# A change to a kernel

A Trainium2 kernel in Tile for eight cores. Each change is traced through the code before it is run; then its result is given, and at the end why.

## The inputs

From the reference program:

~~~python
D_MODEL = 1024
BATCH = 1
SEQ = 1024
DEPTH = 1
ATT_HEADS = 8
ATT_HEAD_DIM = 64
ATT_WIDTH = ATT_HEADS * ATT_HEAD_DIM
Q_BLOCK = 128
FORGET_BIAS_CENTER = 2.0
GM_GROUPS = 4
GM_GROUP_DIM = 128
GM_WIDTH = GM_GROUPS * GM_GROUP_DIM
GM_CHUNK = 128
PEER_HEADS = 8
PEER_KEY_DIM = 256
PEER_HALF = PEER_KEY_DIM // 2
N_KEYS = 128
N_EXPERTS = N_KEYS * N_KEYS
PEER_TOPK = 16
PEER_TOK_BLOCK = 128
IN_COLS = 3 * ATT_WIDTH + ATT_HEADS + 2 * GM_WIDTH + 2 * D_MODEL
SPLIT_POINTS = (ATT_WIDTH, 2 * ATT_WIDTH, 3 * ATT_WIDTH, 3 * ATT_WIDTH + ATT_HEADS,
                3 * ATT_WIDTH + ATT_HEADS + 2 * GM_WIDTH,
                3 * ATT_WIDTH + ATT_HEADS + 2 * GM_WIDTH + D_MODEL)
EPS = 1e-6
kernel_name = "fox_gmlp_peer_adaln_hybrid"
_drawn_inputs = setup_float32
def setup_float32(seed: int = 0) -> dict:
    key = jax.random.key(0)
    ks = jax.random.split(key, 20)
    nrm = jax.random.normal
    L, D = DEPTH, D_MODEL
    return {
        "x": nrm(ks[0], (BATCH, SEQ, D), jnp.float32),
        "c": nrm(ks[1], (BATCH, D), jnp.float32),
        "w_mod": nrm(ks[2], (L, D, 6 * D), jnp.float32) * (0.5 * D ** -0.5),
        "b_mod": nrm(ks[3], (L, 6 * D), jnp.float32) * 0.02,
        "norm1_g": 1.0 + 0.05 * nrm(ks[4], (L, D), jnp.float32),
        "w_in": nrm(ks[5], (L, D, IN_COLS), jnp.float32) * D ** -0.5,
        "b_forget": FORGET_BIAS_CENTER + 0.5 * nrm(ks[6], (L, ATT_HEADS), jnp.float32),
        "ln_v_g": 1.0 + 0.05 * nrm(ks[7], (L, GM_WIDTH), jnp.float32),
        "w_spatial": nrm(ks[8], (L, GM_GROUPS, GM_CHUNK, GM_CHUNK), jnp.float32) * GM_CHUNK ** -0.5,
        "b_spatial": 1.0 + 0.1 * nrm(ks[9], (L, GM_GROUPS, GM_CHUNK), jnp.float32),
        "w_branch_a": nrm(ks[10], (L, ATT_WIDTH, D), jnp.float32) * ATT_WIDTH ** -0.5,
        "w_branch_b": nrm(ks[11], (L, GM_WIDTH, D), jnp.float32) * GM_WIDTH ** -0.5,
        "w_out": nrm(ks[12], (L, D, D), jnp.float32) * D ** -0.5,
        "norm2_g": 1.0 + 0.05 * nrm(ks[13], (L, D), jnp.float32),
        "w_query": nrm(ks[14], (L, D, PEER_HEADS * PEER_KEY_DIM), jnp.float32) * D ** -0.5,
        "sub_keys": nrm(ks[15], (L, PEER_HEADS, 2, N_KEYS, PEER_HALF), jnp.float32) * PEER_HALF ** -0.5,
        "expert_u": nrm(ks[16], (L, N_EXPERTS, D), jnp.float32) * D ** -0.5,
        "expert_v": nrm(ks[17], (L, N_EXPERTS, D), jnp.float32) * PEER_HEADS ** -0.5,
        "final_g": 1.0 + 0.05 * nrm(ks[18], (D,), jnp.float32),
    }
def setup_float32(seed=0):
    import zlib
    import numpy as np
    out = dict(_drawn_inputs(seed))
    spreads = {}
    factors = {'b_mod': 3.358,
     'norm1_g': 4.522,
     'b_forget': 2.716,
     'ln_v_g': 8.0,
     'b_spatial': 4.318,
     'norm2_g': 14.066}
    for name, (base, spread) in spreads.items():
        noise = np.random.default_rng([zlib.crc32(name.encode()), seed]).standard_normal(out[name].shape)
        drawn = base * np.exp(spread * noise) if base else spread * noise
        out[name] = __import__('jax').numpy.asarray(drawn.astype(out[name].dtype))
    for name, factor in factors.items():
        out[name] = (out[name] * factor).astype(out[name].dtype)
    return out
def setup_inputs():
    return {k: jnp.asarray(v).astype(jnp.bfloat16) for k, v in setup_float32(0).items()}
~~~

## The kernel

This version passes the check below.

~~~python
from contextlib import ExitStack
import numpy as np
import ml_dtypes
import concourse.bass as bass
from concourse import mybir
AF = mybir.ActivationFunctionType
OP = mybir.AluOpType
AX = mybir.AxisListType
F32 = mybir.dt.float32
BF16 = mybir.dt.bfloat16
I32 = mybir.dt.int32
U16 = mybir.dt.uint16
PS = bass.MemoryType.PSUM
GROUPS = [list(range(8))]
EPS = 1e-6
CORES = ("core_a", "core_b", "hbm")
TC = 16
def input_shard_spec():
    return {
        "b_forget": (None, CORES),
        "expert_u": (None, CORES, None),
        "expert_v": (None, CORES, None),
    }
def _consts():
    bf = ml_dtypes.bfloat16
    ident = np.eye(128, dtype=np.float32)
    tri = np.triu(np.ones((128, 128), np.float32))
    neg = np.where(np.arange(128)[None, :] > np.arange(128)[:, None], -1e30, 0.0).astype(np.float32)
    mask = np.zeros((112, 8), np.float32)
    for r in range(24):
        mask[64 + r, r % 8] = 1.0
    for r in range(16):
        mask[96 + r, r % 8] = 1.0
    iota = np.tile(np.arange(128, dtype=np.int32), (128, 1))
    iob = np.repeat(np.arange(128, dtype=np.float32), TC)[None, :]
    return dict(
        identb=ident.astype(bf), identf=ident, tri=tri, neg=neg.astype(bf), negt=neg.T.astype(bf),
        mask=mask, iota=iota, iob=iob.astype(bf),
    )
def kernel(tc, ins, outs):
    nc = tc.nc
    out = outs[0]
    V, A, T, G, S = nc.vector, nc.scalar, nc.tensor, nc.gpsimd, nc.sync
    KB = 1024
    pid = nc.sync.partition_id()
    cd = {k: nc.inline_tensor(np.ascontiguousarray(v), name="k_" + k) for k, v in _consts().items()}
    with (
        tc.tile_pool(name="m", bufs=1) as m,
        tc.tile_pool(name="sm", bufs=1) as sm,
        tc.tile_pool(name="psum", bufs=1, space=PS) as psum,
    ):
        def at(kb, shape, dt, name, bufs=1):
            return m.tile(shape, dt, name=name, tag=name, offset=int(kb * KB), bufs=bufs)
        def ps1(shape, dt=F32, name="ps1"):
            return psum.tile(shape, dt, name=name, tag="b1", bufs=4)
        def ps2(shape, dt=F32, name="ps2"):
            return psum.tile(shape, dt, name=name, tag="b2", bufs=2)
        identb = sm.tile([128, 128], BF16, name="identb")
        identf = sm.tile([128, 128], F32, name="identf")
        iota = sm.tile([128, 128], I32, name="iota")
        mod_cols = sm.tile([128, 16], F32, name="mod_cols")
        ng = sm.tile([128, 72], BF16, name="ng")
        mhalf = sm.tile([128, 1], F32, name="mhalf")
        epst = sm.tile([128, 1], F32, name="epst")
        c_sb = sm.tile([128, 8], BF16, name="c_sb")
        bfor = sm.tile([128, 1], BF16, name="bfor")
        mask8 = sm.tile([112, 8], F32, name="mask8")
        tiles = (tc, ins, out, nc, pid, cd, at, ps1, ps2, m, sm)
        with tc.manual_schedule():
            _body(*tiles, identb, identf, iota, mod_cols, ng, mhalf, epst, c_sb, bfor, mask8)
def _body(tc, ins, out, nc, pid, cd, at, ps1, ps2, m, sm, identb, identf, iota, mod_cols, ng, mhalf, epst, c_sb, bfor,
          mask8):
    V, A, T, G, S = nc.vector, nc.scalar, nc.tensor, nc.gpsimd, nc.sync
    KB = 1024
    A.preload_act_table_set("natural_log_exp_and_others")
    S.dma_start(out=c_sb[:], in_=ins["c"][0, :].rearrange("(p k) -> p k", p=128))
    wmd = ins["w_mod"][0].rearrange("(p k) m -> p k m", p=128)
    w_mod1 = at(90, [128, 8, 256], BF16, "w_mod1")
    for k in range(0, 8, 4):
        S.dma_start(out=w_mod1[:, k:k + 4], in_=wmd[:, k:k + 4, bass.ds(pid * 256, 256)])
    S.dma_start(out=identb[:], in_=cd["identb"][:, :])
    ngr = at(59.5, [72, 128], BF16, "ngr")
    for w, g in enumerate((ins["norm1_g"][0, :], ins["norm2_g"][0, :], ins["final_g"][:])):
        S.dma_start(out=ngr[w * 8:w * 8 + 8, :], in_=g.rearrange("(k p) -> k p", p=128))
    S.dma_start(out=ngr[24:72, :], in_=ins["b_mod"][0, :].rearrange("(k p) -> k p", p=128))
    def ring(name):
        return m.tile([128, 1024], BF16, name=name, tag="ring", offset=122 * KB, bufs=8)
    xs = []
    wall = at(146, [128, 8, 577], BF16, "wall")
    w_in = ins["w_in"][0].rearrange("(k p) c -> p k c", p=128)
    def xload(b):
        xt = ring("xt")
        S.dma_start(out=xt[:], in_=ins["x"][0, b * 128:(b + 1) * 128, :])
        xs.append(xt)
    def wload(c0, c1, src):
        S.dma_start(out=wall[:, :, c0:c1], in_=w_in[:, :, bass.ds(src, c1 - c0)])
    for b in range(4):
        xload(b)
    wload(128, 192, pid * 64 + 1024)
    wload(192, 193, pid + 1536)
    wload(0, 64, pid * 64)
    wload(64, 128, pid * 64 + 512)
    for b in range(4, 8):
        xload(b)
    wload(193, 321, pid * 128 + 1544)
    A.dma_start(out=bfor[:], in_=ins["b_forget"][0:1, 0:1].broadcast_to([128, 1]))
    A.dma_start(out=identf[:], in_=cd["identf"][:, :])
    tri = at(6, [128, 128], F32, "tri")
    neg = at(4, [128, 128], BF16, "neg")
    negt = at(4.25, [128, 128], BF16, "negt")
    lng = at(6.5, [128, 512], BF16, "lng")
    wsp = at(7.5, [128, 4, 128], BF16, "wsp")
    bsp = at(8.5, [128, 4, 128], BF16, "bsp")
    S.dma_start(out=mask8[:], in_=cd["mask"][:, :])
    S.dma_start(out=tri[:], in_=cd["tri"][:, :])
    S.dma_start(out=neg[:], in_=cd["neg"][:, :])
    S.dma_start(out=negt[:], in_=cd["negt"][:, :])
    wload(321, 449, pid * 128 + 2568)
    wload(449, 577, pid * 128 + 3592)
    w_mod2 = at(106, [128, 8, 512], BF16, "w_mod2")
    S.dma_start(out=w_mod2[:], in_=wmd[:, :, bass.ds(pid * 512 + 2048, 512)])
    S.dma_start(out=wsp[:], in_=ins["w_spatial"][0].rearrange("g t s -> t g s"))
    S.dma_start(out=lng[:], in_=ins["ln_v_g"][0:1, :].broadcast_to([128, 512]))
    S.dma_start(out=bsp[:], in_=ins["b_spatial"][0:1].broadcast_to([128, 4, 128]))
    V.memset(mhalf[:], -0.5)
    V.memset(epst[:], EPS)
    qT = at(186.5, [112, 1024], BF16, "qT")
    kT = at(188.5, [112, 1024], BF16, "kT")
    vb = at(199.75, [128, 8, 65], BF16, "vb")
    one = sm.tile([128, 128], F32, name="one")
    lf = sm.tile([128, 9], F32, name="lf")
    cp = sm.tile([128, 88], BF16, name="cp")
    mp = sm.tile([128, 112], BF16, name="mp")
    G.memset(qT[64:96, :], -1.0)
    G.memset(kT[64:96, :], 0.0)
    G.memset(kT[96:112, :], 1.0)
    G.memset(vb[:, :, 64:65], 1.0)
    V.memset(one[:], 1.0)
    V.memset(lf[:, 0:1], 0.0)
    V.memset(cp[:], 0.0)
    V.memset(mp[:], 0.0)
    sc = sm.tile([128, 8], F32, name="sc")
    sil = sm.tile([128, 8], BF16, name="sil")
    A.activation(sc[:], c_sb[:], AF.Exp, scale=-1.0)
    V.tensor_scalar(sc[:], sc[:], 1.0, None, OP.add)
    V.reciprocal(sc[:], sc[:])
    V.tensor_tensor(sil[:], sc[:], c_sb[:], OP.mult)
    def modmm(n, w, cc, raw, sem):
        pm = ps1([128, n], name="pm")
        for j in range(n):
            for k in range(8):
                T.matmul(pm[:, j:j + 1], w[:, k, j * 128:(j + 1) * 128], sil[:, k:k + 1], start=k == 0, stop=k == 7)
        mine = sm.tile([128, n], F32, name="mine%d" % n)
        V.tensor_copy(mine[:], pm[:])
        inc = cc.remote_dma_broadcast_einops(raw[:], mine[:], remote_sem=sem, repeat="R p f -> S p R f")
        cc.wait_inc(sem, inc, acquire=[raw[:]])
    raw1, raw2 = [sm.tile([128, 8, n], F32, name="raw%d" % n) for n in (2, 4)]
    with tc.collective(replica_groups=GROUPS, shared_outs=[raw1[:]], sems=1) as cc:
        modmm(2, w_mod1, cc, raw1, cc.sems[0])
    mod2 = sm.tile([128, 32], F32, name="mod2")
    xT = at(74, [128, 8, 1024], BF16, "xT")
    ssq = sm.tile([128, 8], F32, name="ssq")
    rst = sm.tile([128, 8], F32, name="rst")
    a1 = sm.tile([128, 8], F32, name="a1")
    a2 = sm.tile([128, 8], F32, name="a2")
    shb = sm.tile([128, 8, 2], BF16, name="shb")
    wm = at(155.25, [128, 8, 577], BF16, "wm")
    def xtr(b):
        junk = at(190.5, [128, 1024], BF16, "junk")
        A.activation(junk[:], xs[b][:], AF.Square, accum_out=ssq[:, b:b + 1])
        pt = ps1([128, 8, 128], BF16, name="pt")
        for k in range(8):
            T.transpose(pt[:, k, :], xs[b][:, k * 128:(k + 1) * 128], identb[:])
        return pt
    def xev(b, pt):
        V.tensor_copy(xT[:, :, b * 128:(b + 1) * 128], pt[:])
    for b in range(4):
        xev(b, xtr(b))
    png = ps1([128, 72], BF16, name="png")
    T.transpose(png[:], ngr[:], identb[0:72, 0:72])
    V.tensor_copy(ng[:], png[:])
    V.tensor_tensor(mod_cols[:], raw1[:].rearrange("p r j -> p (r j)"), ng[:, 24:40], OP.add)
    V.scalar_tensor_tensor(a1[:], mod_cols[:, 8:16], 1.0, ng[:, 0:8], OP.add, OP.mult)
    V.tensor_copy(shb[:, :, 0], mod_cols[:, 0:8])
    V.tensor_tensor(shb[:, :, 1], mod_cols[:, 0:8], shb[:, :, 0], OP.subtract)
    for k in range(8):
        V.tensor_scalar(wm[:, k, 0:193], wall[:, k, 0:193], a1[:, k:k + 1], None, OP.mult)
    pwarm = ps1([128, 128], name="pwarm")
    for _ in range(16):
        T.matmul(pwarm[:], identb[:], identb[:], start=True, stop=True)
    pbv = ps1([128, 65], name="pbv")
    for k in range(8):
        for w in range(2):
            T.matmul(pbv[:], shb[:, k, w:w + 1].broadcast_to([128, 128]), wall[:, k, 128:193],
                     start=k + w == 0, stop=k + w == 8)
    pbq = ps1([128, 2], name="pbq")
    for k in range(8):
        T.matmul(pbq[:], wall[:, k, 0:128], shb[:, k, :], start=k == 0, stop=k == 7)
    vbias = sm.tile([128, 65], F32, name="vbias")
    biasq = sm.tile([128, 1], F32, name="biasq")
    bias3 = sm.tile([128, 3], F32, name="bias3")
    bq8 = sm.tile([128, 1], F32, name="bq8")
    fbias = sm.tile([128, 1], F32, name="fbias")
    pv = ps2([128, 8, 128], name="pv")
    def vmm_(b):
        for k in range(8):
            T.matmul(pv[:, b, 0:65], xT[:, k, b * 128:(b + 1) * 128], wm[:, k, 128:193], start=k == 0, stop=k == 7)
    pqs = []
    def qkmm(h, k0=0, k1=8):
        if k0 == 0:
            pqs.append(ps1([128, 512], name="pq"))
        for k in range(k0, k1):
            T.matmul(pqs[h][:], wm[:, k, 0:128], xT[:, k, h * 512:(h + 1) * 512], start=k == 0, stop=k == 7)
    pt = xtr(4)
    V.tensor_copy(vbias[:], pbv[:])
    V.tensor_reduce(biasq[:], pbq[:], AX.X, OP.add)
    xev(4, pt)
    V.tensor_tensor(fbias[:], vbias[:, 64:65], bfor[:], OP.add)
    V.tensor_scalar(bq8[:], biasq[:], 0.125, None, OP.mult)
    for b in range(2):
        vmm_(b)
    xev(5, xtr(5))
    for b in range(2, 4):
        vmm_(b)
    xev(6, xtr(6))
    vmm_(4)
    vmm_(5)
    xev(7, xtr(7))
    A.activation(rst[:], ssq[:], AF.Ln, scale=1.0 / 1024, bias=epst[:])
    A.activation(rst[:], rst[:], AF.Exp, scale=-0.5)
    vmm_(6)
    vmm_(7)
    rhl = sm.tile([128, 8, 2], BF16, name="rhl")
    V.tensor_copy(rhl[:, :, 0], rst[:])
    V.tensor_tensor(rhl[:, :, 1], rst[:], rhl[:, :, 0], OP.subtract)
    for k in range(3):
        A.activation(wm[:, k, 193:321], wall[:, k, 193:321], AF.Copy, scale=a1[:, k:k + 1])
    for k in range(8):
        G.tensor_scalar(wm[:, k, 321:577], wall[:, k, 321:577], a1[:, k:k + 1], None, OP.mult)
    keysT = at(0, [128, 16, 128], BF16, "keysT")
    def keys_tr(l8):
        pk = ps2([128, 8, 128], BF16, name="pk")
        for n in range(8):
            T.transpose(pk[:, n, :], kn[:, l8 * 8 + n, :], identb[:])
        A.copy(keysT[:].rearrange("d l (a j) -> d j l a", j=16)[:, l8 * 8:l8 * 8 + 8],
               pk[:].rearrange("d j (l a) -> d j l a", a=8))
    uT = at(10, [128, 8, 2048], BF16, "uT")
    uns = {}
    def uload(e):
        uns[e] = ring("un")
        return S.dma_start(out=uns[e][:], in_=ins["expert_u"][0, e * 128:(e + 1) * 128, :])
    def after(late, early):
        tc.add_manual_dep(late.ins, early.ins.name, mybir.DependencyInfo(
            mybir.DependencyClass.Sync, mybir.DependencyReason.DATA), reason="issue order of loads and exchanges")
    def utr(e, eng, big=False):
        pu = (ps2 if big else ps1)([128, 8, 128], BF16, name="pu")
        for k in range(8):
            T.transpose(pu[:, k, :], uns[e][:, k * 128:(k + 1) * 128], identb[:])
        if eng is A:
            A.copy(uT[:, :, e * 128:(e + 1) * 128], pu[:])
        elif eng is V:
            V.tensor_copy(uT[:, :, e * 128:(e + 1) * 128], pu[:])
        else:
            return pu
    kn = at(98, [128, 16, 128], BF16, "kn")
    S.dma_start(out=kn[:], in_=ins["sub_keys"][0].rearrange("h p (a j) d -> (h p a) j d", j=16))
    for e in range(8):
        uload(e)
    wb = at(138, [128, 4, 1024], BF16, "wb")
    S.dma_start(out=wb[:], in_=ins["w_branch_b"][0].rearrange("(k p) m -> p k m", p=128))
    wa = at(90, [128, 4, 1024], BF16, "wa")
    S.dma_start(out=wa[:], in_=ins["w_branch_a"][0].rearrange("(k p) m -> p k m", p=128))
    x_own = at(180.5, [128, 1024], BF16, "x_own")
    S.dma_start(out=x_own[:], in_=ins["x"][0, bass.ds(pid * 128, 128), :])
    wo = at(106, [128, 8, 1024], BF16, "wo")
    wod = ins["w_out"][0].rearrange("(k p) m -> p k m", p=128)
    S.dma_start(out=wo[:, 0:4], in_=wod[:, 0:4])
    S.dma_start(out=wo[:, 4:8], in_=wod[:, 4:8])
    prb = ps2([128, 8, 128], name="prb")
    for b in range(8):
        for w in range(2):
            T.matmul(prb[:, b, :], rhl[:, b, w:w + 1].broadcast_to([128, 128]), identb[:], start=w == 0, stop=w == 1)
    rb = at(182.5, [128, 1024], F32, "rb")
    qkmm(0, 0, 4)
    vt = at(195, [128, 8, 65], F32, "vt")
    fl = sm.tile([128, 8], F32, name="fl")
    nab = sm.tile([128, 8], F32, name="nab")
    lex = sm.tile([128, 8], F32, name="lex")
    V.tensor_tensor(fl[:], pv[:, :, 64], rst[:], OP.mult)
    V.tensor_scalar(fl[:], fl[:], fbias[:], None, OP.add)
    V.scalar_tensor_tensor(nab[:], fl[:], -1.0, fl[:], OP.mult, OP.min)
    A.activation(nab[:], nab[:], AF.Exp)
    A.activation(nab[:], nab[:], AF.Ln, bias=1.0)
    A.copy(rb[:].rearrange("p (b t) -> p b t", b=8), prb[:])
    for k in range(3, 8):
        A.activation(wm[:, k, 193:321], wall[:, k, 193:321], AF.Copy, scale=a1[:, k:k + 1])
    V.tensor_tensor(vt[:], pv[:, :, 0:65], rst[:].unsqueeze(2).broadcast_to([128, 8, 65]), OP.mult)
    V.scalar_tensor_tensor(lf[:, 1:9], fl[:], 0.0, nab[:], OP.min, OP.subtract)
    V.tensor_tensor_scan(lex[:], one[:, 0:8], lf[:, 0:8], 0.0, OP.mult, OP.add)
    V.tensor_tensor(vb[:, :, 0:64], vt[:, :, 0:64], vbias[:, 0:64].unsqueeze(1).broadcast_to([128, 8, 64]), OP.add)
    pc = ps1([128, 8], name="pc")
    T.matmul(pc[:], tri[:], lf[:, 1:9], start=True, stop=False)
    T.matmul(pc[:], one[:], lex[:], start=False, stop=True)
    qkmm(0, 4)
    qkmm(1, 0, 3)
    def qk_evac(h):
        hs = slice(h * 512, (h + 1) * 512)
        qk = at(170.5, [128, 512], F32, "qk", bufs=2)
        V.tensor_tensor(qk[:], pqs[h][:], rb[:, hs], OP.mult)
        A.activation(qT[0:64, hs], qk[0:64, :], AF.Identity, scale=0.125, bias=bq8[0:64, :])
        A.activation(kT[0:64, hs], qk[64:128, :], AF.Identity, bias=biasq[64:128, :])
    zs = at(164.5, [128, 8, 128], BF16, "zs")
    zgs = [at(166.5 + 2 * n, [128, 8, 128], BF16, "zg%d" % n) for n in range(2)]
    def zmm(n, h, pz=None):
        ks = range(8) if pz is None else range(4, 8)
        if pz == "first":
            ks = range(4)
        if pz in (None, "first"):
            pz = ps1([128, 512], name="pz")
        for k in ks:
            T.matmul(pz[:], wm[:, k, 193 + n * 128:321 + n * 128], xT[:, k, h * 512:(h + 1) * 512],
                     start=k == 0, stop=k == 7)
        return pz
    zts = {}
    def zcopy(h, pz):
        zts[h] = at(66 + 2 * h, [128, 512], F32, "zt0%d" % h)
        A.copy(zts[h][:], pz[:])
    def zevac(n, h, pz):
        zt = at(70, [128, 512], F32, "zt", bufs=2)
        V.tensor_tensor(zt[:], pz[:], rb[:, h * 512:(h + 1) * 512], OP.mult)
        return A.activation(zgs[n - 1][:, h * 4:(h + 1) * 4, :], zt[:].rearrange("p (b t) -> p b t", b=4), AF.Identity,
                     bias=bias3[:, n:n + 1])
    r1 = sm.tile([128, 8], F32, name="r1")
    r2 = sm.tile([128, 8], F32, name="r2")
    V.tensor_copy(cp[:, 64:72], pc[:])
    V.tensor_tensor(r1[:], pc[:], cp[:, 64:72], OP.subtract)
    V.tensor_copy(cp[:, 72:80], r1[:])
    V.tensor_tensor(r2[:], r1[:], cp[:, 72:80], OP.subtract)
    V.tensor_copy(cp[:, 80:88], r2[:])
    qk_evac(0)
    pct = ps1([88, 128], BF16, name="pct")
    T.transpose(pct[:], cp[:], identb[:])
    qkmm(1, 3)
    def cumrows(hf):
        ms = slice(4 * hf, 4 * hf + 4)
        V.tensor_tensor(kT[64:88, hf * 512:(hf + 1) * 512].rearrange("p (b k) -> p b k", b=4),
                        pct[64:88, :].unsqueeze(1).broadcast_to([24, 4, 128]),
                        mask8[64:88, ms].unsqueeze(2).broadcast_to([24, 4, 128]), OP.mult)
    cumrows(0)
    qk_evac(1)
    cumrows(1)
    mxs = sm.tile([128, 8], F32, name="mxs")
    mres = sm.tile([128, 8], F32, name="mres")
    pT = at(190.5, [128, 36, 128], BF16, "pT")
    off = {}
    o = 0
    for hf in range(2):
        for j in range(4 * hf + 4):
            off[hf, j] = o
            o += hf * 4 + 4 - max(j, hf * 4)
    def smm(i):
        n = (i + 1) * 128
        sp = ps2([128, 1024], name="sp")
        for c0 in range(0, n, 512):
            c1 = min(n, c0 + 512)
            last = c1 == n
            T.matmul(sp[:, c0:c1], qT[0:88, i * 128:n], kT[0:88, c0:c1], start=True, stop=not last)
            if last:
                T.matmul(sp[:, i * 128:n], identb[:], neg[:], start=False, stop=True)
        return sp
    def smx(i, sp):
        V.tensor_reduce(mxs[:, i:i + 1], sp[:, 0:(i + 1) * 128], AX.X, OP.max, negate=True)
    def mparts(hf):
        ms = slice(4 * hf, 4 * hf + 4)
        V.tensor_copy(mp[:, 96 + 4 * hf:100 + 4 * hf], mxs[:, ms])
        V.tensor_tensor(mres[:, ms], mxs[:, ms], mp[:, 96 + 4 * hf:100 + 4 * hf], OP.subtract)
        V.tensor_copy(mp[:, 104 + 4 * hf:108 + 4 * hf], mres[:, ms])
        pmt = ps1([112, 128], BF16, name="pmt")
        T.transpose(pmt[:], mp[:], identb[:])
        return pmt
    def mrows(hf, pmt):
        V.tensor_tensor(qT[96:112, hf * 512:hf * 512 + 512].rearrange("p (b k) -> p b k", b=4),
                        pmt[96:112, :].unsqueeze(1).broadcast_to([16, 4, 128]),
                        mask8[96:112, 4 * hf:4 * hf + 4].unsqueeze(2).broadcast_to([16, 4, 128]), OP.mult)
    def pexp(hf, j):
        q0 = max(j * 128, hf * 512)
        n = hf * 512 + 512 - q0
        st_ = ps1([128, 512], name="st_")
        diag = j >= 4 * hf
        T.matmul(st_[:, 0:n], kT[:, j * 128:(j + 1) * 128], qT[:, q0:q0 + n], start=True, stop=not diag)
        if diag:
            T.matmul(st_[:, 0:128], identb[:], negt[:], start=False, stop=True)
        o = off[hf, j]
        A.activation(pT[:, o:o + n // 128, :], st_[:, 0:n].rearrange("p (b q) -> p b q", q=128), AF.Exp)
    yT = at(151, [128, 1024], BF16, "yT")
    def pvy(hf):
        py = ps1([128, 4, 128], name="py")
        for i in range(4 * hf, 4 * hf + 4):
            for j in range(i + 1):
                T.matmul(py[:, i % 4, 0:65], pT[:, off[hf, j] + i - max(j, 4 * hf), :], vb[:, j, :],
                         start=j == 0, stop=j == i)
        return py
    def yout(hf, py):
        rs = sm.tile([128, 4], F32, name="rs", tag="rs", bufs=2)
        ysc = at(153, [128, 4, 2, 64], BF16, "ysc", bufs=2)
        V.reciprocal(rs[:], py[:, :, 64])
        V.tensor_tensor(ysc[:], py[:, :, 0:64].unsqueeze(2).broadcast_to([128, 4, 2, 64]),
                        rs[:].unsqueeze(2).unsqueeze(3).broadcast_to([128, 4, 2, 64]), OP.mult)
        pyt = ps1([128, 4, 128], BF16, name="pyt")
        for i in range(4):
            T.transpose(pyt[:, i, :], ysc[:, i].rearrange("t w d -> t (w d)"), identb[:])
        return V.tensor_copy(yT[:, hf * 512:(hf + 1) * 512].rearrange("p (b q) -> p b q", b=4), pyt[:])
    zr = at(170.5, [128, 8, 128], BF16, "zr")
    zgr = [at(172.5 + 2 * n, [128, 8, 128], BF16, "zgr%d" % n) for n in range(2)]
    ya = at(102, [128, 8, 128], BF16, "ya")
    yp = at(104, [128, 4, 128], BF16, "yp")
    A.preload_act_table_set("exp_and_others")
    exchanges = ExitStack()
    cc = exchanges.enter_context(tc.collective(
        replica_groups=GROUPS, shared_outs=[t[:] for t in (zr, ya, zgr[0], zgr[1], raw2)], sems=5))
    sps = [smm(0), smm(1)]
    pbc = ps1([128, 3, 2], name="pbc")
    for n, c0 in enumerate((193, 321, 449)):
        for k in range(8):
            T.matmul(pbc[:, n, :], wall[:, k, c0:c0 + 128], shb[:, k, :], start=k == 0, stop=k == 7)
    smx(0, sps[0])
    sp2 = smm(2)
    smx(1, sps[1])
    sp3 = smm(3)
    smx(2, sp2)
    sp4 = smm(4)
    smx(3, sp3)
    sp5 = smm(5)
    pmt = mparts(0)
    pz00 = zmm(0, 0, "first")
    smx(4, sp4)
    mrows(0, pmt)
    smx(5, sp5)
    smx(6, smm(6))
    for j in range(4):
        pexp(0, j)
    smx(7, smm(7))
    zcopy(0, zmm(0, 0, pz00))
    pyA = pvy(0)
    pmt = mparts(1)
    mrows(1, pmt)
    modmm(4, w_mod2, cc, raw2, cc.sems[4])
    for j in range(6):
        pexp(1, j)
    pz01 = zmm(0, 1, "first")
    for j in range(6, 8):
        pexp(1, j)
    yout(0, pyA)
    pyB = pvy(1)
    pus = [utr(0, None, True)]
    zcopy(1, zmm(0, 1, pz01))
    y_done = yout(1, pyB)
    pus.append(utr(1, None, True))
    for h in range(2):
        V.tensor_tensor(zts[h][:], zts[h][:], rb[:, h * 512:(h + 1) * 512], OP.mult)
    V.tensor_reduce(bias3[:], pbc[:], AX.X, OP.add)
    for h in range(2):
        A.activation(zs[:, h * 4:(h + 1) * 4, :], zts[h][:].rearrange("p (b t) -> p b t", b=4), AF.Gelu_apprx_tanh,
                     bias=bias3[:, 0:1])
    g1row = at(176.5, [128, 1024], F32, "g1row")
    for e in range(8, 10):
        d = uload(e)
        if e == 8:
            after(d, y_done)
    wqs = []
    wqd = ins["w_query"][0].rearrange("(k p) m -> p k m", p=128)
    def wqload(n):
        w = at(42 + 8 * n, [128, 8, 512], BF16, "wq%d" % n)
        wqs.append(w)
        return [S.dma_start(out=w[:, k:k + 4], in_=wqd[:, k:k + 4, n * 512:(n + 1) * 512]) for k in (0, 4)]
    rv = sm.tile([128, 1], F32, name="rv")
    st = sm.tile([128, 6], F32, name="st")
    mv = sm.tile([128, 2], F32, name="mv")
    vl = at(146, [128, 512], F32, "vl")
    vl2 = at(148, [128, 512], BF16, "vl2")
    wsT = at(105, [128, 4, 128], BF16, "wsT")
    a2a = "R p (S f) -> S p R f"
    inc1 = cc.remote_dma_broadcast_einops(ya[:], yT[:], remote_sem=cc.sems[1], rearrange=a2a)
    inc0 = cc.remote_dma_broadcast_einops(
        zr[:], zs[:].rearrange("p r t -> p (r t)"), remote_sem=cc.sems[0], rearrange=a2a)
    cc.wait_inc(cc.sems[0], inc0, acquire=[zr[:]])
    g0_done = zevac(1, 0, zmm(1, 0))
    after(wqload(0)[0], g0_done)
    for e in range(2):
        V.tensor_copy(uT[:, :, e * 128:(e + 1) * 128], pus[e][:])
    pw = ps1([128, 4, 128], BF16, name="pw")
    for g in range(4):
        T.transpose(pw[:, g, :], wsp[:, g, :], identb[:])
    V.tensor_tensor(wsT[:], pw[:], tri[:].unsqueeze(1).broadcast_to([128, 4, 128]), OP.mult)
    zevac(1, 1, zmm(1, 1))
    inc2 = cc.remote_dma_broadcast_einops(
        zgr[0][:], zgs[0][:].rearrange("p r t -> p (r t)"), remote_sem=cc.sems[2], rearrange=a2a)
    V.tensor_tensor(mod2[:], raw2[:].rearrange("p r j -> p (r j)"), ng[:, 40:72], OP.add)
    V.scalar_tensor_tensor(a2[:], mod2[:, 16:24], 1.0, ng[:, 8:16], OP.add, OP.mult)
    pz20 = zmm(2, 0)
    mdram = nc.dram_tensor("mod_scratch", [8, 128], F32)
    grow = at(50, [8, 128], F32, "grow")
    pg = ps1([8, 128], name="pg")
    T.transpose(pg[:], mod2[:, 0:8], identf[:])
    A.activation(grow[:], pg[:], AF.Copy, scale=0.5)
    S.dma_start(out=mdram[:, :], in_=grow[:])
    S.dma_start(out=g1row[:], in_=mdram[:, :].rearrange("r f -> (r f)").unsqueeze(0).broadcast_to([128, 1024]))
    pvv = ps1([128, 4, 128], BF16, name="pvv")
    for g in range(4):
        T.transpose(pvv[:, g, :], zr[:, 4 + g, :], identb[:])
    V.bn_stats(st[:], pvv[:].rearrange("p g t -> p (g t)"))
    V.bn_aggr(mv[:], st[:])
    V.tensor_scalar(rv[:], mv[:, 1:2], EPS, None, OP.add)
    G.tensor_tensor(rv[:], rv[:], mhalf[:], OP.pow)
    cc.wait_inc(cc.sems[1], inc1, acquire=[ya[:]])
    for w in range(2):
        V.tensor_copy(yp[64 * w:64 * w + 64], ya[64 * w:64 * w + 64].rearrange("p (n w) t -> p n w t", w=2)[:, :, w, :])
    zevac(2, 0, pz20)
    V.tensor_scalar(vl[:], pvv[:].rearrange("p g t -> p (g t)"), mv[:, 0:1], rv[:], OP.subtract, OP.mult)
    V.tensor_tensor(vl2[:], vl[:], lng[:], OP.mult)
    g_done = zevac(2, 1, zmm(2, 1))
    inc3 = cc.remote_dma_broadcast_einops(
        zgr[1][:], zgs[1][:].rearrange("p r t -> p (r t)"), remote_sem=cc.sems[3], rearrange=a2a)
    cc.wait_inc(cc.sems[2], inc2, acquire=[zgr[0][:]])
    cc.wait_inc(cc.sems[3], inc3, acquire=[zgr[1][:]])
    exchanges.close()
    after(wqload(1)[1], g_done)
    wqload(2)
    wqload(3)
    gts = [at(160.5 + 4 * n, [128, 8, 128], F32, "gt%d" % n) for n in range(2)]
    for n in range(2):
        A.activation(gts[n][:], zgr[n][:], AF.Tanh, scale=0.5)
    pmx = ps1([128, 4, 128], name="pmx")
    for g in range(4):
        T.matmul(pmx[:, g, :], vl2[:, g * 128:(g + 1) * 128], wsT[:, g, :], start=True, stop=True)
    ybf = at(158.5, [128, 4, 128], F32, "ybf")
    ybT = at(149, [128, 4, 128], BF16, "ybT")
    V.tensor_tensor(ybf[:], pmx[:], bsp[:], OP.add)
    V.tensor_tensor(ybT[:], ybf[:], zr[:, 0:4, :], OP.mult)
    ma = at(186.5, [128, 8, 128], F32, "ma")
    mb = at(182.5, [128, 8, 128], F32, "mb")
    mgT = at(190.5, [128, 8, 128], BF16, "mgT")
    pa = ps2([128, 8, 128], name="pa")
    for n in range(8):
        for k in range(4):
            T.matmul(pa[:, n, :], wa[:, k, n * 128:(n + 1) * 128], yp[:, k, :], start=k == 0, stop=k == 3)
    pbs = [ps1([128, 4, 128], name="pb") for _ in range(2)]
    for n in range(8):
        for k in range(4):
            T.matmul(pbs[n // 4][:, n % 4, :], wb[:, k, n * 128:(n + 1) * 128], ybT[:, k, :], start=k == 0, stop=k == 3)
    V.scalar_tensor_tensor(ma[:], gts[0][:], 1.0, pa[:], OP.add, OP.mult)
    for h in range(2):
        n = slice(4 * h, 4 * h + 4)
        V.scalar_tensor_tensor(mb[:, n], gts[1][:, n, :], 1.0, pbs[h][:], OP.add, OP.mult)
        V.tensor_tensor(mgT[:, n], ma[:, n], mb[:, n], OP.add)
    utr(2, A, True)
    utr(3, A, True)
    h2T = at(4, [128, 8, 128], BF16, "h2T")
    x1 = at(6, [128, 1024], F32, "x1")
    ss2 = sm.tile([128, 2], F32, name="ss2")
    rs2 = sm.tile([128, 1], F32, name="rs2")
    t1 = at(192.5, [128, 1024], F32, "t1")
    pos = [ps1([128, 512], name="po") for _ in range(2)]
    for k0 in (0, 4):
        for h in range(2):
            for k in range(k0, k0 + 4):
                T.matmul(pos[h][:], mgT[:, k, :], wo[:, k, h * 512:(h + 1) * 512], start=k == 0, stop=k == 7)
    for h in range(2):
        hs = slice(h * 512, (h + 1) * 512)
        V.tensor_tensor(t1[:, hs], pos[h][:], g1row[:, hs], OP.mult)
        V.tensor_tensor(x1[:, hs], t1[:, hs], x_own[:, hs], OP.add)
        jk = at(164.5, [128, 512], BF16, "jk")
        A.activation(jk[:], x1[:, hs], AF.Square, accum_out=ss2[:, h:h + 1])
    keys_tr(0)
    keys_tr(1)
    pus = [utr(e, None) for e in (4, 5)]
    S.dma_start(out=iota[:], in_=cd["iota"][:, :])
    iob = at(186.5, [128, 128, TC], BF16, "iob")
    S.dma_start(out=iob[:].rearrange("p i t -> p (i t)"), in_=cd["iob"][0:1, :].broadcast_to([128, 128 * TC]))
    V.tensor_tensor(rs2[:], ss2[:, 0:1], ss2[:, 1:2], OP.add)
    V.tensor_scalar(rs2[:], rs2[:], 1.0 / 1024, EPS, OP.mult, OP.add)
    G.tensor_tensor(rs2[:], rs2[:], mhalf[:], OP.pow)
    V.tensor_copy(uT[:, :, 4 * 128:5 * 128], pus[0][:])
    xn2 = at(197, [128, 1024], BF16, "xn2")
    V.tensor_scalar(xn2[:], x1[:], rs2[:], None, OP.mult)
    phs = [ps1([128, 4, 128], BF16, name="ph") for _ in range(2)]
    for k in range(8):
        T.transpose(phs[k // 4][:, k % 4, :], xn2[:, k * 128:(k + 1) * 128], identb[:])
    for k in range(4):
        V.tensor_scalar(h2T[:, k, :], phs[0][:, k, :], a2[:, k:k + 1], mod2[:, 8 + k:9 + k], OP.mult, OP.add)
    for k in range(4, 8):
        h2_done = A.activation(h2T[:, k, :], phs[1][:, k - 4, :], AF.Identity, scale=a2[:, k:k + 1],
                               bias=mod2[:, 8 + k:9 + k])
    A.copy(uT[:, :, 5 * 128:6 * 128], pus[1][:])
    for e in range(10, 14):
        d = uload(e)
        if e == 10:
            after(d, h2_done)
    h2all = at(74, [128, 8, 8, 128], BF16, "h2all")
    with tc.collective(replica_groups=GROUPS, shared_outs=[h2all[:]], sems=1) as cc:
        inc = cc.remote_dma_broadcast_einops(
            h2all[:].rearrange("p r k t -> p r (k t)"), h2T[:].rearrange("p k t -> p (k t)"),
            remote_sem=cc.sems[0], repeat="R p f -> S p R f")
        cc.wait_inc(cc.sems[0], inc, acquire=[h2all[:]])
    acts = [at(90 + 16 * ch, [128, 16, 8, 64], BF16, "act%d" % ch) for ch in range(2)]
    units = [(e, ch) for ch in range(2) for e in range(16)]
    def unit(n):
        for e, ch in units[:n]:
            cs = slice(ch * 64, ch * 64 + 64)
            pe = ps1([128, 8, 64], name="pe")
            for k in range(8):
                T.matmul(pe[:], uT[:, k, e * 128:(e + 1) * 128], h2all[:, :, k, cs], start=k == 0, stop=k == 7)
            A.activation(acts[ch][:, e], pe[:], AF.Gelu_apprx_tanh)
        del units[:n]
    top = at(190.5, [128, 16, 16], F32, "top")
    qhl = {}
    def query(l4):
        pq2 = ps1([128, 4, 128], name="pq2")
        for n in range(4):
            l = l4 * 4 + n
            for k in range(8):
                T.matmul(pq2[:, n, :], wqs[l4][:, k, n * 128:(n + 1) * 128], h2T[:, k, :], start=k == 0, stop=k == 7)
        qh = at(162.5, [128, 4, 128], BF16, "qh", bufs=4)
        ql = at(166.5, [128, 4, 128], BF16, "ql", bufs=4)
        A.copy(qh[:], pq2[:])
        V.tensor_tensor(ql[:], pq2[:], qh[:], OP.subtract)
        qhl[l4] = qh, ql
    def score(l8):
        sk = at(170.5, [128, 8, 128], F32, "sk", bufs=2)
        psc = ps2([128, 8, 128], name="psc")
        for n in range(8):
            qh, ql = qhl[(l8 * 8 + n) // 4]
            T.matmul(psc[:, n, :], qh[:, n % 4, :], keysT[:, l8 * 8 + n, :], start=True, stop=False)
            T.matmul(psc[:, n, :], ql[:, n % 4, :], keysT[:, l8 * 8 + n, :], start=False, stop=True)
        V.scalar_tensor_tensor(sk[:].bitcast(I32), psc[:].bitcast(I32), -128,
                               iota[:].unsqueeze(1).broadcast_to([128, 8, 128]), OP.bitwise_and, OP.bitwise_or)
        return sk
    def topk(l8, sk):
        ls = range(8)
        for n in ls:
            V.max(top[:, l8 * 8 + n, 0:8], sk[:, n, :])
        for n in ls:
            V.match_replace(sk[:, n, :], top[:, l8 * 8 + n, 0:8], sk[:, n, :], -3e38)
        for n in ls:
            V.max(top[:, l8 * 8 + n, 8:16], sk[:, n, :])
    x1h = at(192.5, [128, 1024], BF16, "x1h")
    x1l = at(194.5, [128, 1024], BF16, "x1l")
    A.copy(x1h[:], x1[:])
    V.tensor_tensor(x1l[:], x1[:], x1h[:], OP.subtract)
    for l4 in range(4):
        query(l4)
    s0 = score(0)
    s1 = score(1)
    topk(0, s0)
    topk(1, s1)
    for e in range(14, 16):
        uload(e)
    x1T = at(0, [128, 8, 128], F32, "x1T")
    utr(6, A)
    px = ps2([128, 8, 128], name="px")
    for k in range(8):
        T.matmul(px[:, k, :], x1h[:, k * 128:(k + 1) * 128], identb[:], start=True, stop=False)
        T.matmul(px[:, k, :], x1l[:, k * 128:(k + 1) * 128], identb[:], start=False, stop=True)
    A.copy(x1T[:], px[:])
    for n in range(8):
        if n == 0:
            utr(7, A)
        utr(8 + n, A)
        unit(1)
    top4 = top[:].rearrange("t (h p) a -> t h p a", p=2)
    it = at(191.5, [128, 16, 16], I32, "it")
    it4 = it[:].rearrange("t (h p) a -> t h p a", p=2)
    topi = top[:].bitcast(I32).rearrange("t (h p) a -> t h p a", p=2)
    V.tensor_scalar(it4[:, :, 0, :], topi[:, :, 0, :], 127, 7, OP.bitwise_and, OP.logical_shift_left)
    V.tensor_scalar(it4[:, :, 1, :], topi[:, :, 1, :], 127, None, OP.bitwise_and)
    cand = at(192.5, [128, 8, 50], F32, "cand")
    cidx = at(194.25, [128, 8, 50], I32, "cidx")
    off_ = 0
    for a0, nb in ((0, 16), (1, 8), (2, 5), (3, 4), (4, 3), (5, 2), (6, 2), (7, 2)):
        o = slice(off_, off_ + nb)
        V.tensor_tensor(cand[:, :, o], top4[:, :, 1, 0:nb],
                        top4[:, :, 0, a0:a0 + 1].broadcast_to([128, 8, nb]), OP.add)
        V.tensor_tensor(cidx[:, :, o], it4[:, :, 1, 0:nb],
                        it4[:, :, 0, a0:a0 + 1].broadcast_to([128, 8, nb]), OP.bitwise_or)
        off_ += nb
    o = slice(off_, off_ + 8)
    V.tensor_tensor(cand[:, :, o], top4[:, :, 0, 8:16], top4[:, :, 1, 0:1].broadcast_to([128, 8, 8]), OP.add)
    V.tensor_tensor(cidx[:, :, o], it4[:, :, 0, 8:16], it4[:, :, 1, 0:1].broadcast_to([128, 8, 8]), OP.bitwise_or)
    assert off_ + 8 == 50
    m1 = sm.tile([128, 8, 8], F32, name="m1")
    m2 = sm.tile([128, 8, 8], F32, name="m2")
    tmp = at(196, [128, 8, 50], F32, "tmp")
    ex = at(197.75, [128, 8, 50], F32, "ex")
    for h in range(8):
        V.max(m1[:, h, :], cand[:, h, :])
    V.tensor_tensor(ex[:], cand[:], m1[:, :, 0:1].broadcast_to([128, 8, 50]), OP.subtract)
    A.activation(ex[:], ex[:], AF.Exp)
    for h in range(8):
        V.match_replace(tmp[:, h, :], m1[:, h, :], cand[:, h, :], -3e38)
    for h in range(8):
        V.max(m2[:, h, :], tmp[:, h, :])
    unit(4)
    V.tensor_tensor(tmp[:], cand[:], m2[:, :, 7:8].broadcast_to([128, 8, 50]), OP.is_ge)
    V.tensor_tensor(ex[:], ex[:], tmp[:], OP.mult)
    zz = sm.tile([128, 8], F32, name="zz")
    V.tensor_reduce(zz[:], ex[:], AX.X, OP.add)
    V.reciprocal(zz[:], zz[:])
    key = at(192.5, [128, 8, 50], F32, "key")
    keyh = key[:].bitcast(BF16).rearrange("t h (c two) -> t h c two", two=2)
    keyu = key[:].bitcast(U16).rearrange("t h (c two) -> t h c two", two=2)
    V.tensor_tensor(keyh[:, :, :, 1], ex[:], zz[:].unsqueeze(2).broadcast_to([128, 8, 50]), OP.mult)
    V.tensor_copy(keyu[:, :, :, 0], cidx[:])
    ww = at(190.5, [128, 8, 16], F32, "ww")
    for h in range(8):
        V.max(ww[:, h, 0:8], key[:, h, :])
    for h in range(8):
        V.match_replace(key[:, h, :], ww[:, h, 0:8], key[:, h, :], -1.0)
    for h in range(8):
        V.max(ww[:, h, 8:16], key[:, h, :])
    wi = ww[:].rearrange("t h a -> t (h a)").bitcast(I32)
    ij = at(191.5, [128, 2, 128], I32, "ij")
    sl = at(196, [128, 3, 128], BF16, "sl")
    V.tensor_scalar(ij[:, 0, :], wi, 7, 127, OP.logical_shift_right, OP.bitwise_and)
    V.tensor_scalar(ij[:, 1, :], wi, 127, None, OP.bitwise_and)
    V.tensor_copy(sl[:, 0:2, :], ij[:])
    V.tensor_copy(sl[:, 2, :], ww[:].rearrange("t h a -> t (h a)").bitcast(BF16).rearrange(
        "t (s two) -> t s two", two=2)[:, :, 1])
    psl = ps1([128, 3, 128], BF16, name="psl")
    for n in range(3):
        T.transpose(psl[:, n, :], sl[:, n, :], identb[:])
    slT = at(197.75, [128, 3, 128], BF16, "slT")
    V.tensor_copy(slT[:], psl[:])
    unit(1)
    vv0 = at(154, [128, 16, 512], BF16, "vv0")
    vsrc = ins["expert_v"][0].rearrange("(e p) d -> p e d", p=128)
    grecv = at(122, [128, 2, 8, 16, 64], BF16, "grecv")
    gsend = at(42, [128, 2, 128, 64], BF16, "gsend")
    for n in range(4):
        d = S.dma_start(out=vv0[:, n * 4:n * 4 + 4], in_=vsrc[:, n * 4:n * 4 + 4, 0:512])
        if n == 0:
            after(d, h2_done)
    for ch in range(2):
        for t0 in range(0, 64, TC):
            ts = slice(ch * 64 + t0, ch * 64 + t0 + TC)
            ohi = at(170.5, [128, 128, TC], BF16, "ohi", bufs=2)
            ohj = at(178.5, [128, 128, TC], BF16, "ohj", bufs=2)
            V.tensor_tensor(ohj[:], slT[:, 1, ts].unsqueeze(1).broadcast_to([128, 128, TC]), iob[:], OP.is_equal)
            V.tensor_tensor(ohi[:], slT[:, 0, ts].unsqueeze(1).broadcast_to([128, 128, TC]), iob[:], OP.is_equal)
            V.tensor_tensor(ohi[:], ohi[:], slT[:, 2, ts].unsqueeze(1).broadcast_to([128, 128, TC]), OP.mult)
            for t1_ in range(0, TC, 8):
                pgm = ps2([128, 8, 128], name="pgm")
                for t in range(8):
                    T.matmul(pgm[:, t, :], ohj[:, :, t1_ + t], ohi[:, :, t1_ + t], start=True, stop=True)
                A.copy(gsend[:, ch, :, t0 + t1_:t0 + t1_ + 8].rearrange("p i t -> p t i"), pgm[:])
            unit(1 + (t0 // TC) % 2)
        with tc.collective(replica_groups=GROUPS, shared_outs=[grecv[:, ch]], sems=1) as cc:
            inc = cc.remote_dma_broadcast_einops(
                grecv[:, ch].rearrange("p r i t -> p r (i t)"),
                gsend[:, ch].rearrange("p i t -> p (i t)"),
                remote_sem=cc.sems[0], rearrange="R p (S f) -> S p R f")
            cc.wait_inc(cc.sems[0], inc, acquire=[grecv[:, ch]])
    def gmul(ch):
        for e in range(16):
            V.tensor_tensor(acts[ch][:, e], acts[ch][:, e], grecv[:, ch, :, e, :], OP.mult)
    gmul(0)
    dfg = at(198.5, [128, 8, 128], BF16, "dfg")
    V.tensor_tensor(dfg[:], identb[:].unsqueeze(1).broadcast_to([128, 8, 128]),
                    ng[:, 16:24].unsqueeze(2).broadcast_to([128, 8, 128]), OP.mult)
    unit(99)
    gmul(1)
    vv1 = at(10, [128, 16, 512], BF16, "vv1")
    for n in range(4):
        S.dma_start(out=vv1[:, n * 4:n * 4 + 4], in_=vsrc[:, n * 4:n * 4 + 4, 512:1024])
    chunks = ((0, 64, 170.5, 42, 190.5), (64, 40, 181.5, 50, 192.5), (104, 24, 178.5, 55, 194))
    outv = out[0].rearrange("(r p) d -> p r d", p=128)
    x2s, yos = {}, {}
    def vmm(c, ks):
        t0, tn, pkb = chunks[c][:3]
        if 0 in ks:
            parts[c] = at(pkb, [128, 8, 8, tn], BF16, "part%d" % c)
        for k in ks:
            vvd, k0 = (vv0, k * 128) if k < 4 else (vv1, k * 128 - 512)
            po2 = ps1([128, 8, tn], name="po2")
            for e in range(16):
                T.matmul(po2[:], vvd[:, e, k0:k0 + 128], acts[t0 // 64][:, e, :, t0 % 64:t0 % 64 + tn], start=e == 0, stop=e == 15)
            A.activation(parts[c][:, :, k, :], po2[:], AF.Copy, scale=mod2[:, 24 + k:25 + k])
    recvs = [at(chunks[c][3], [128, 8, 8, chunks[c][1]], BF16, "recv%d" % c) for c in range(3)]
    yalls = [at((74, 58, 26)[c], [chunks[c][1], 8, 1024], BF16, "yall%d" % c) for c in range(3)]
    rinc, yinc = {}, {}
    def vsend(cc, c):
        rinc[c] = cc.remote_dma_broadcast_einops(
            recvs[c][:].rearrange("p r k t -> p r (k t)"), parts[c][:].rearrange("p s k t -> p (s k t)"),
            remote_sem=cc.sems[c], rearrange="R p (S f) -> S p R f")
    def vwait(cc, c):
        cc.wait_inc(cc.sems[c], rinc[c], acquire=[recvs[c][:]])
    def ysend(cc, c):
        yinc[c] = cc.remote_dma_broadcast_einops(
            yalls[c][:], yos[c][:], remote_sem=cc.sems[3 + c], repeat="R p f -> S p R f")
    def ywait(cc, c):
        t0, tn = chunks[c][:2]
        cc.wait_inc(cc.sems[3 + c], yinc[c], acquire=[yalls[c][:]])
        S.dma_start(out=outv[t0:t0 + tn], in_=yalls[c][:])
    def resid(c):
        t0, tn, _, _, kb = chunks[c]
        ts = slice(t0, t0 + tn)
        x2 = at(kb, [128, 8, tn], F32, "x2_%d" % c)
        x2b = at((6, 7, 7.75)[c], [128, 8, tn], BF16, "x2b%d" % c)
        sq = at((8.25, 9.25, 194.75)[c], [128, 8, tn], BF16, "sq%d" % c)
        if c < 2:
            V.tensor_reduce(x2[:], recvs[c][:].rearrange("p r k t -> p k t r"), AX.X, OP.add)
            V.tensor_tensor(x2[:], x2[:], x1T[:, :, ts], OP.add)
        else:
            pr = ps1([128, 8, tn], name="pr")
            for r in range(8):
                T.matmul(pr[:], identb[:], recvs[c][:, r], start=r == 0, stop=r == 7)
            V.tensor_tensor(x2[:], pr[:], x1T[:, :, ts], OP.add)
        if c < 2:
            V.tensor_copy(x2b[:], x2[:])
        else:
            A.copy(x2b[:], x2[:])
        V.tensor_tensor(sq[:], x2[:], x2[:], OP.mult)
        x2s[c] = x2b, sq
    def final(c):
        t0, tn = chunks[c][:2]
        x2b, sq = x2s[c]
        yo = at((186.5, 188.5, 170.5)[c], [tn, 1024], BF16, "yo%d" % c)
        rs3 = sm.tile([tn, 1], F32, name="rs3_%d" % c)
        pss = ps1([tn, 1], name="pss")
        for k in range(8):
            T.matmul(pss[:], sq[:, k, :], oneb[:], start=k == 0, stop=k == 7)
        pyos = [ps1([tn, 4, 128], name="pyo") for _ in range(2)]
        for k in range(8):
            T.matmul(pyos[k // 4][:, k % 4, :], x2b[:, k, :], dfg[:, k, :], start=True, stop=True)
        V.tensor_scalar(rs3[:], pss[:], 1.0 / 1024, EPS, OP.mult, OP.add)
        G.tensor_tensor(rs3[:], rs3[:], mhalf[0:tn], OP.pow)
        V.tensor_scalar(yo[:, 0:512].rearrange("t (k d) -> t k d", k=4), pyos[0][:], rs3[:], None, OP.mult)
        A.activation(yo[:, 512:1024].rearrange("t (k d) -> t k d", k=4), pyos[1][:], AF.Copy, scale=rs3[:])
        yos[c] = yo
    parts = {}
    oneb = sm.tile([128, 1], BF16, name="oneb")
    V.memset(oneb[:], 1.0)
    with tc.collective(replica_groups=GROUPS, shared_outs=[q[:] for q in recvs + yalls], sems=6) as cc:
        vmm(0, range(8))
        vsend(cc, 0)
        vwait(cc, 0)
        vmm(1, range(5))
        resid(0)
        final(0)
        ysend(cc, 0)
        vmm(1, range(5, 8))
        vsend(cc, 1)
        ywait(cc, 0)
        vwait(cc, 1)
        vmm(2, range(5))
        resid(1)
        vmm(2, (5,))
        final(1)
        ysend(cc, 1)
        vmm(2, (6, 7))
        vsend(cc, 2)
        ywait(cc, 1)
        vwait(cc, 2)
        resid(2)
        final(2)
        ysend(cc, 2)
        ywait(cc, 2)
~~~

## The check

Each version is built for the chip and then run in the instruction-level simulator with its race detector on. The run must end, and the outputs must be finite and agree with the reference within bounds. A version can fail by a data race, a semaphore race, a deadlock, NaN or inf, wrong values, a read of memory that it has not written, or a refusal by the build. The simulator fills memory that was never written with NaN and refuses most reads of bytes that still belong to an earlier tile. Tile gives a tile its slot at its first write; tiles of one tag take their slots in the order in which the code first writes them, while other ready work may be reordered; a deadlock over slots is found when the kernel is built. The race detector takes semaphore waits and drains, with what follows from them, as order. Queue order serves between TensorE's matmuls and transposes, except in the row-tile case below; on another engine it does not order a compute instruction's write after an earlier compute instruction's read, whatever the distance. It also counts as data races, when nothing orders them, two engines on one PSUM bank and 32-partition quadrant, reads included; two matmuls from different row tiles of one tiling mode into one bank and quadrant; and two Pool instructions in which different Q7 cores both read or both write the same 16 partitions, the cores being counted from each operand's start partition. A wait on an engine's compute instruction covers its earlier compute instructions. Most reads of SBUF or PSUM bytes last written under another tensor's name are refused, padding included.

## Change 1, to the kernel above

~~~diff
--- before.py
+++ after.py
@@ -486,6 +486,7 @@
     cc.wait_inc(cc.sems[0], inc0, acquire=[zr[:]])
     g0_done = zevac(1, 0, zmm(1, 0))
     after(wqload(0)[0], g0_done)
+    wqload(1)
     for e in range(2):
         V.tensor_copy(uT[:, :, e * 128:(e + 1) * 128], pus[e][:])
     pw = ps1([128, 4, 128], BF16, name="pw")
@@ -503,8 +504,6 @@
     pg = ps1([8, 128], name="pg")
     T.transpose(pg[:], mod2[:, 0:8], identf[:])
     A.activation(grow[:], pg[:], AF.Copy, scale=0.5)
-    S.dma_start(out=mdram[:, :], in_=grow[:])
-    S.dma_start(out=g1row[:], in_=mdram[:, :].rearrange("r f -> (r f)").unsqueeze(0).broadcast_to([128, 1024]))
     pvv = ps1([128, 4, 128], BF16, name="pvv")
     for g in range(4):
         T.transpose(pvv[:, g, :], zr[:, 4 + g, :], identb[:])
@@ -524,8 +523,10 @@
     cc.wait_inc(cc.sems[2], inc2, acquire=[zgr[0][:]])
     cc.wait_inc(cc.sems[3], inc3, acquire=[zgr[1][:]])
     exchanges.close()
-    after(wqload(1)[1], g_done)
+    d = S.dma_start(out=mdram[:, :], in_=grow[:])
+    after(d, g_done)
     wqload(2)
+    S.dma_start(out=g1row[:], in_=mdram[:, :].rearrange("r f -> (r f)").unsqueeze(0).broadcast_to([128, 1024]))
     wqload(3)
     gts = [at(160.5 + 4 * n, [128, 8, 128], F32, "gt%d" % n) for n in range(2)]
     for n in range(2):
@@ -730,7 +731,7 @@
         T.transpose(psl[:, n, :], sl[:, n, :], identb[:])
     slT = at(197.75, [128, 3, 128], BF16, "slT")
     V.tensor_copy(slT[:], psl[:])
-    unit(1)
+    unit(2)
     vv0 = at(154, [128, 16, 512], BF16, "vv0")
     vsrc = ins["expert_v"][0].rearrange("(e p) d -> p e d", p=128)
     grecv = at(122, [128, 2, 8, 16, 64], BF16, "grecv")
~~~

### Trace

1. Hunks, in order.
   - Hunk 1 adds `wqload(1)` right after `wqload(0)`: tile `wq1` at 42 + 8 = 50 KiB, written by two SP DMAs.
   - Hunk 2 takes out the store of `grow` to `mdram` and the broadcast load into `g1row`.
   - Hunk 3 drops the old `wqload(1)` with its `after(..., g_done)`, puts the store there under `after(d, g_done)`, and puts the `g1row` load between `wqload(2)` and `wqload(3)`.
   - Hunk 4 turns one `unit(1)` into `unit(2)`; its tag is b1 and it writes `act0`.

2. Bytes of the query weights. `w = at(42 + 8 * n, [128, 8, 512], BF16, ...)` takes 8·512·2 = 8192 bytes a partition. So wq0 is 42–50 KiB, wq1 50–58, wq2 58–66 and wq3 66–74. `uT` spans 10–42, so wq0 and wq1 both start clear of it. `ngr` at 59.5 and the `zt` tiles at 66–74 belong to the ranges of wq2 and wq3, whose place in the code has not moved.

3. What else lies in 50–58 at this moment? `grow = at(50, [8, 128], F32, "grow")` takes 128·4 = 512 bytes, 50–50.5 KiB. That is the front of wq1: row k = 0, columns 0 to 255. The partitions 0–7 are shared as well, and a smaller partition count still reserves its bytes on all 128.

4. Order before the change: `A.activation(grow[:], pg[:], ...)` wrote grow, the SP store read it, and only then did `wqload(1)` write wq1. Grow's last accessor preceded wq1's first write, so the range passed from grow to wq1.

5. Order after the change: `wqload(1)` comes first, with both DMAs writing wq1. Then `zevac(1, 1, ...)`, the mod2 lines and the transpose into `pg` follow, and then the activation makes the first write of `grow`. A tile takes its slot at its first write, so wq1 holds 50–58 when grow asks for 50–50.5.

6. When does wq1 give the range up? A release depends on all accessors. The readers are in `query(1)`: `T.matmul(pq2[:, n, :], wqs[l4][:, k, ...], h2T[:, k, :], ...)` with l4 = 1, far below.

7. Does that reader need the grow activation? It reads `h2T`, whose halves come from `xn2`, hence `x1`, hence `t1 = pos * g1row`. `g1row` is loaded from `mdram`, which is stored from `grow`. So the chain is: grow's write needs wq1's release; the release needs query(1); query(1) needs h2T, x1, g1row, mdram, grow. The cycle closes on data alone, without queue order. ScalarE adds another link, since `h2_done` sits behind the grow activation on that engine.

8. Could grow be given its slot ahead of wq1? The body is under `tc.manual_schedule()`, with wq1 written first in code. Suppose the order were swapped all the same: wq1's DMAs would then wait for grow's release, whose last reader is the store, now issued on the same SP queue behind `wqload(1)`. SP would sit on wq1's wait and never reach the store. Both orders stop.

9. Could the overlap go unnoticed and corrupt data instead? The same pool reuses ranges throughout by offset (w_mod1 and wa at 90, zr and sk at 170.5), so overlapping offsets must be turned into waits on earlier holders. Were they not, grow would overwrite wq1 and query(1) would read bytes last written under grow's name. That is the weaker possibility.

10. Remaining places. The store and load keep their order through `mdram`: the store is issued, then `wqload(2)`, then the load, and a DMA that reads what an earlier one wrote needs its completion wait; Tile derives that from the DRAM tensor's accesses. `g1row` at 176.5–180.5 is still written before `t1`. That part closes.

11. `unit(2)`: eight trips of `unit(1)` give 8, `unit(4)` makes 12, and the new line makes 14 of 32. The first chunk loop adds 1+2+1+2 = 6, giving 20, so the sixteen ch = 0 units are all issued before `gmul(0)`. The second loop gives 26 and `unit(99)` takes the last six. `act1` at 106–122 follows `wo`, whose matmuls are long past. No fault here.

12. Weighing: the one fault is the 512 bytes shared by `grow` and `wq1`, with the early `wqload(1)` taking them first while wq1's last read depends on grow. It holds on every schedule, and a wait over slots is found at build. The forecast is a deadlock.

Verdict before the run: it deadlocks (chance of passing: 4 in 100).

### Result

The version deadlocked.

~~~text
concourse.bass_interp.DeadlockException: Deadlock detected!
Tile grow_912 (needed by I-915, InstActivation from kernel.py::506) is waiting for a slot of tag 'grow' (without tag= or offset=, a tile's tag is its name) of pool 'm' (bufs=1); live tiles on the bytes of that tag's free slots: wq1_877.
Tile pu_1054 (needed by I-1055, InstMatmult from kernel.py::258) is waiting for a slot of tag 'b2' of pool 'psum' (bufs=2); all of that tag's slots are held by pa_972, pu_1044.
If the tiles on a line above must be live at the same time, raise bufs= for their tag or give some of them another tag.
If tiles on the same bytes must be live at the same time, give one of them other bytes, for example with offset= or a larger ring window.
Core 0, ins I-930, InstActivation from kernel.py::331 deadlocked waiting for instruction I-915, InstActivation from kernel.py::506 to start in instruction I-930
Core 0, ins I-944, InstActivation from kernel.py::331 deadlocked waiting for instruction I-930, InstActivation from kernel.py::331 to start in instruction I-944
Core 0, ins I-945, InstRemoteDMABroadcastHostgenTriggerAnt from kernel.py::521 deadlocked waiting for instruction I-930, InstActivation from kernel.py::331 to complete in instruction I-945
Core 0, ins I-945, InstRemoteDMABroadcastHostgenTriggerAnt from kernel.py::521 deadlocked waiting for instruction I-944, InstActivation from kernel.py::331 to complete in instruction I-945
Core 0, ins I-946, InstRemoteWaitInc from kernel.py::523 deadlocked waiting for instruction I-945, InstRemoteDMABroadcastHostgenTriggerAnt from kernel.py::521 to start in instruction I-946
Core 0, ins I-947, InstRemoteWaitInc from kernel.py::524 deadlocked waiting for instruction I-945, InstRemoteDMABroadcastHostgenTriggerAnt from kernel.py::521 to complete in instruction I-947
Core 0, ins I-947, InstRemoteWaitInc from kernel.py::524 deadlocked waiting for instruction I-946, InstRemoteWaitInc from kernel.py::523 to start in instruction I-947
[cut]
~~~

## Trying a fix

Steps 3 to 7 found this: grow_912, needed by I-915 at line 506, waits for wq1_877 on the shared 512 bytes. The repair must give grow bytes outside wq1; 9.5–10 KiB lies between bsp and uT, and its next tile, x1, depends on grow's store. The message is cut.

~~~diff
--- before.py
+++ after.py
@@ -501,5 +501,5 @@
     pz20 = zmm(2, 0)
     mdram = nc.dram_tensor("mod_scratch", [8, 128], F32)
-    grow = at(50, [8, 128], F32, "grow")
+    grow = at(9.5, [8, 128], F32, "grow")
     pg = ps1([8, 128], name="pg")
     T.transpose(pg[:], mod2[:, 0:8], identf[:])
~~~

bsp ends at 9.5 KiB and uT starts at 10, so the 512 bytes of grow fit exactly and wait for no tile. x1 at 6–10 takes them next, after t1 has read g1row and hence after the store. The total stays unchanged. The b2 line follows from ScalarE standing still. The remaining risk is a fault in the moved DMAs or unit(2) that the deadlock hid; none shows in the code. Chance of passing: 92 in 100.

The patched version passed the check.

The run confirms that 9.5–10 KiB was free for `grow` and that the deadlock hid no second fault for this check; the patched version was not run on a chip. The patch cures the fault for the check by giving `grow` bytes of its own beside `wq1`. It adds no wait of `grow` on another tile and gives up no part of the change. No run tested the moved DMAs or `unit(2)` alone. The code shows no other place to mend.

## Why change 1 failed

The rule, from the message, is that a tile cannot take a slot while another live tile holds its bytes. Tiles placed by offset on shared bytes keep their first writes in program order, each waiting for the last use of the tiles written earlier on its bytes. In the kernel above, `wqload(1)` came after the `mdram` store, the last reader of `grow`, so `grow` never waited for `wq1`.

On a chip. The build stops while the instructions are being ordered, so no program exists and nothing reaches a chip.

The trace in hindsight. The forecast was right. Steps 3 to 7 decided it and hold: step 3 found the 512 shared bytes, step 5 the order of the first writes, step 7 the chain from `query(1)` back to `grow`. Step 8's swapped order and step 9's silent overwrite were not run in that form; the result settles step 9's doubt, for the overlap became a wait. The patched version keeps the moved store and load and `unit(2)`, so the places closed in steps 10 and 11 pass in the simulator.

To carry over. When a load is moved earlier into a tile placed by offset, list every tile on those bytes whose first write now comes after it. For each, check whether any use of the loaded tile depends on that later tile, for example through data or, under `tc.manual_schedule()`, because it stands behind that tile's first write on an engine's queue.
